# Two conditioned transformer layers with a bidirectional state-space scan and attention

A Trainium2 kernel in Tile, and a series of changes to it. Each change is traced through the code, then its result is given.

The kernel first runs `s5`: VectorE builds complex powers and tables in `params`, and a list of timed closures, sorted by time, interleaves table building, transposes on TensorE, modulation weights and a 95-step scan over the 96 chunk states. A GLU, a feed-forward layer, attention with rotary tables, a second feed-forward layer and a final normalisation follow, with matrix products made from high and low float32r halves. The `s5` phase draws most of its large buffers from the 14 `blk` slots of `blkp`, and its PSUM tiles, apart from `A8`, from `tp`, `b` and `ad`. Tile derives all waits from the accesses, and it grants the slots of one tag in the order of the first writes in the code.

## The inputs

The reference program's inputs, by name, type and shape:

~~~text
x: float32 [1, 512, 1024]
c: float32 [1, 1024]
ctx: float32 [1, 256, 1024]
c_ctx: float32 [1024]
ada_w: float32 [2, 1024, 6144]
ada_b: float32 [2, 6144]
norm_mix_g: float32 [2, 1024]
norm_ffn_g: float32 [2, 1024]
s5_a_re: float32 [1, 2, 64, 64]
s5_a_im: float32 [1, 2, 64, 64]
s5_log_dt: float32 [1, 2, 64]
s5_b_re: float32 [1, 2, 64, 64, 16]
s5_b_im: float32 [1, 2, 64, 64, 16]
s5_c_re: float32 [1, 2, 64, 16, 64]
s5_c_im: float32 [1, 2, 64, 16, 64]
s5_d: float32 [1, 1024]
s5_w_glu: float32 [1, 1024, 2048]
attn_w_qkv: float32 [1, 1024, 1536]
attn_q_g: float32 [1, 64]
attn_k_g: float32 [1, 64]
attn_w_o: float32 [1, 1024, 1024]
ffn_w1: float32 [2, 1024, 4096]
ffn_w2: float32 [2, 4096, 1024]
final_g: float32 [1024]
~~~

## The kernel

This version passes the check below. Parts that the changes do not touch are left out, as marked.

~~~python
import math
import numpy as np
from contextlib import ExitStack
import concourse.bass as bass
import concourse.tile as tile
from concourse import mybir
F32 = mybir.dt.float32
F32R = mybir.dt.float32r
I32 = mybir.dt.int32
AF = mybir.ActivationFunctionType
OP = mybir.AluOpType
PSUM = bass.MemoryType.PSUM
D = 1024
NL, NC_, NT = 512, 256, 768
EPS = 1e-6
SLOT = 2048
def f32(ap):
    return ap.bitcast(F32)
class Kern:
    def __init__(s, tc, A, out, dbg=None):
        s.tc, s.nc, s.A, s.out, s.dbg = tc, tc.nc, A, out, dbg
        s.V, s.S, s.P, s.T, s.G = tc.nc.vector, tc.nc.scalar, tc.nc.tensor, tc.nc.tensor, tc.nc.gpsimd
        s.dma = tc.nc.sync.dma_start
    def tt(s, o, a, b, op):
        return s.V.tensor_tensor(o, a, b, op=op)
    def ts(s, o, a, s1, op0, s2=None, op1=None):
        if op1 is None:
            return s.V.tensor_scalar(o, a, s1, None, op0=op0)
        return s.V.tensor_scalar(o, a, s1, s2, op0=op0, op1=op1)
    def stt(s, o, a, sc, b, op0, op1):
        return s.V.scalar_tensor_tensor(o, a, sc, b, op0=op0, op1=op1)
    def slot(s, shape, dt=F32, name="blk"):
        return s.blk.tile(shape, dt, name=name, tag="blk")
    def consts(s):
        c = s.cst
        A = s.A
        s.ident = c.tile([128, 128], F32, name="ident")
        s.cc = c.tile([128, 8, 2], F32, name="cc")
        s.dma(s.cc, A["cc"])
        s.dma(s.ident, A["ident"])
        s.abT = c.tile([128, 2, 48], F32, name="abT")
        s.gT = c.tile([128, 2, 2, 8], F32, name="gT")
        s.mod = c.tile([128, 2, 48, 2], F32, name="mod")
        s.gsc = c.tile([128, 2, 2, 8, 2], F32, name="gsc")
        s.eps = c.tile([128, 1], F32, name="eps")
        s.V.memset(s.eps, EPS)
        s.ones = c.tile([128, 128], F32R, name="ones")
        s.sil = c.tile([128, 8, 32], F32, name="sil")
        s.G.memset(s.sil, 0.0)
        sg = c.tile([128, 8, 2], F32, name="sg")
        s.S.activation(sg, s.cc, AF.Sigmoid)
        s.tt(s.sil[:, :, 0:2], s.cc, sg, OP.mult)
        on = s.m1.tile([128, 128], F32, name="on", tag="w4")
        s.G.memset(on, 1.0)
        s.S.activation(s.ones, on, AF.Copy)
    def ada_load(s, l, r, k, pool=None):
        t = pool.tile([128, SLOT], F32, name="adaw", bufs=2) if pool else s.slot([128, SLOT], name="adaw")
        s.dma(t, s.A["ada_w"][l, k * 128:(k + 1) * 128, r * 2048:(r + 1) * 2048])
        return t
    def ada_mm(s, acc, w, k):
        for q in range(4):
            s.T.matmul(acc[32 * q:32 * q + 32, :], s.sil[:, k, :], w[:, q * 512:(q + 1) * 512],
                       start=k == 0, stop=k == 7, tile_position=(0, 32 * q))
    def ada_fin(s, l, r, acc, stage_pool, psum, tag, ptag, on_pool=False):
        st = stage_pool.tile([128, 512], F32, name="adast", tag=tag) if tag else s.tmp("adast", (128, 512))
        s.S.activation(st, acc, AF.Copy)
        pt = psum.tile([128, 512], F32, name="adapt", tag=ptag, bufs=3 if tag is None else None)
        for b in range(4):
            s.T.transpose(pt[:, b * 128:(b + 1) * 128], st[:, b * 128:(b + 1) * 128], s.ident)
        if on_pool:
            s.S.activation(st, pt, AF.Copy)
            pt = st
        src = pt.rearrange("p (b q z) -> p q b z", b=4, q=4)
        i0 = r * 16
        for z in range(2):
            (s.G if on_pool else s.V).tensor_tensor(
                s.mod[:, l, i0:i0 + 16, z].rearrange("p (q b) -> p q b", q=4), src[:, :, :, z],
                s.abT[:, l, i0:i0 + 16].rearrange("p (q b) -> p q b", q=4), op=OP.add)
    def gain(s, l, which):
        sc = s.mod[:, l, (1 + 3 * which) * 8:(2 + 3 * which) * 8, :]
        for z in range(2):
            s.stt(s.gsc[:, l, which, :, z], sc[:, :, z], 1.0, s.gT[:, l, which, :], OP.add, OP.mult)
    def params(s, v):
        A = s.A
        n = [0]
        def new():
            n[0] += 1
            return v[:, n[0] - 1, :]
        are, aim, ldt = new(), new(), new()
        t1, t2, t3, q, w1, w2 = (new() for _ in range(6))
        ki = new().bitcast(I32)
        MAG = 12582912.0
        def expm1(x, em, P, t1, t2, t3, q, ki):
            s.ts(t1, x, -87.0, OP.max, 88.0, OP.min)
            yield
            s.ts(t2, t1, 1.4426950408889634, OP.mult, MAG, OP.add)
            yield
            s.ts(t2, t2, MAG, OP.subtract)
            yield
            s.stt(t1, t2, -0.693359375, t1, OP.mult, OP.add)
            s.ts(ki, t2, 127.0, OP.add, 8388608.0, OP.mult)
            yield
            s.stt(t1, t2, 2.12194440e-4, t1, OP.mult, OP.add)
            yield
            pw = f32(ki)
            s.ts(q, t1, 1.0 / 5040, OP.mult)
            s.ts(t3, pw, -1.0, OP.add)
            yield
            for c in (1.0 / 720, 1.0 / 120, 1.0 / 24, 1.0 / 6, 0.5, 1.0):
                s.stt(q, q, c, t1, OP.add, OP.mult)
                yield
            s.tt(q, q, pw, OP.mult)
            yield
            s.tt(em, q, t3, OP.add)
            s.tt(P, q, pw, OP.add)
            yield
        def sincos(th, sn, cm, t1, t2, q, cq, w1, w2):
            s.ts(t2, th, 1.0 / (2 * math.pi), OP.mult, MAG, OP.add)
            yield
            s.ts(t2, t2, MAG, OP.subtract)
            yield
            c1 = 6.28125
            c2 = 1.93500518798828125e-3
            c3 = 2 * math.pi - c1 - c2
            for c in (c1, c2, c3):
                s.stt(th, t2, -c, th, OP.mult, OP.add)
                yield
            s.ts(t1, th, 0.25, OP.mult)
            yield
            s.tt(t2, t1, t1, OP.mult)
            yield
            s.ts(q, t2, 1.0 / 362880, OP.mult)
            s.ts(cq, t2, -1.0 / 3628800, OP.mult)
            yield
            for c, d in ((-1.0 / 5040, 1.0 / 40320), (1.0 / 120, -1.0 / 720), (-1.0 / 6, 1.0 / 24)):
                s.stt(q, q, c, t2, OP.add, OP.mult)
                s.stt(cq, cq, d, t2, OP.add, OP.mult)
                yield
            s.stt(sn, q, 1.0, t1, OP.add, OP.mult)
            s.stt(cq, cq, -0.5, t2, OP.add, OP.mult)
            yield
            s.stt(w1, cq, 1.0, sn, OP.add, OP.mult)
            s.stt(w2, sn, -2.0, sn, OP.mult, OP.mult)
            yield
            s.ts(w1, w1, 2.0, OP.mult)
            yield
            s.stt(sn, w2, 1.0, w1, OP.add, OP.mult)
            s.stt(cm, w1, -2.0, w1, OP.mult, OP.mult)
            yield
            s.ts(sn, sn, 2.0, OP.mult)
            yield
        dt, em, mag, th = new(), new(), new(), new()
        k3 = new().bitcast(I32)
        u1, u2, u3, u4, u5 = (new() for _ in range(5))
        sn, cm, cq = new(), new(), new()
        den = new()
        for _ in expm1(ldt, em, dt, t1, t2, t3, q, ki):
            pass
        s.tt(th, dt, aim, OP.mult)
        s.tt(u5, dt, are, OP.mult)
        ga = expm1(u5, em, mag, u1, u2, u3, u4, k3)
        gb = sincos(th, sn, cm, t1, t2, q, cq, w1, w2)
        live = [ga, gb]
        while live:
            live = [g for g in live if next(g, g) is not g]
        s.tt(t1, are, are, OP.mult)
        s.tt(t2, aim, aim, OP.mult)
        s.tt(t1, t1, t2, OP.add)
        s.V.reciprocal(t3, t1)
        PW = s.slot([128, 2, 9, 64], name="pw")
        s.V.memset(PW[:, 0, 0, :], 1.0)
        s.V.memset(PW[:, 1, 0, :], 0.0)
        nr = new()
        s.tt(nr, mag, cm, OP.mult)
        s.tt(nr, nr, em, OP.add)
        s.ts(PW[:, 0, 1, :], nr, 1.0, OP.add)
        im = PW[:, 1, 1, :]
        s.tt(im, mag, sn, OP.mult)
        f = s.m1.tile([128, 3, 64], F32, name="fz")
        s.tt(t1, nr, are, OP.mult)
        s.tt(t2, im, aim, OP.mult)
        s.tt(u1, im, are, OP.mult)
        s.tt(u2, nr, aim, OP.mult)
        s.tt(t1, t1, t2, OP.add)
        s.tt(u1, u1, u2, OP.subtract)
        s.tt(f[:, 0, :], t1, t3, OP.mult)
        s.tt(f[:, 1, :], u1, t3, OP.mult)
        sc = s.m1.tile([128, 2, 8, 64], F32, name="sc8", tag="w4")
        def cmul(o_r, o_i, a_r, a_i, b_r, b_i, m):
            x, y = sc[:, 0, 0:m, :], sc[:, 1, 0:m, :]
            s.tt(x, a_i, b_i, OP.mult)
            s.tt(o_r, a_r, b_r, OP.mult)
            s.tt(y, a_i, b_r, OP.mult)
            s.tt(o_i, a_r, b_i, OP.mult)
            s.tt(o_r, o_r, x, OP.subtract)
            s.tt(o_i, o_i, y, OP.add)
        for lo in (1, 2, 4):
            b = [PW[:, z, lo:lo + 1, :].to_broadcast([128, lo, 64]) for z in range(2)]
            cmul(PW[:, 0, lo + 1:2 * lo + 1, :], PW[:, 1, lo + 1:2 * lo + 1, :],
                 PW[:, 0, 1:lo + 1, :], PW[:, 1, 1:lo + 1, :], b[0], b[1], lo)
        PG = s.slot([128, 3, 8, 64], name="pg")
        PE = s.slot([128, 3, 8, 64], name="pe")
        F, Bk = slice(0, 64), slice(64, 128)
        PI = s.slot([128, 2, 8, 64], name="pi")
        s.V.tensor_copy(PI[F], PW[F, :, 7::-1, :])
        s.V.tensor_copy(PI[Bk], PW[Bk, :, 0:8, :])
        b = [f[:, z:z + 1, :].to_broadcast([128, 8, 64]) for z in range(2)]
        cmul(PG[:, 0], PG[:, 1], PI[:, 0], PI[:, 1], b[0], b[1], 8)
        s.tt(PG[:, 2], PG[:, 0], PG[:, 1], OP.add)
        s.tt(PG[:, 1], PG[:, 1], PG[:, 0], OP.subtract)
        def late():
            s.A8 = s.ps1.tile([128, 4, 2, 64], F32, name="A8")
            s.S.activation(s.A8[:, 0], PW[:, 0, 8, :].unsqueeze(1).to_broadcast([128, 2, 64]), AF.Copy)
            s.S.activation(s.A8[:, 1, 0, :], PW[:, 1, 8, :], AF.Copy)
            s.S.activation(s.A8[:, 1, 1, :], PW[:, 1, 8, :], AF.Copy, scale=-1.0)
            s.S.activation(PE[F, 0:2], PW[F, :, 1:9, :], AF.Copy)
            s.S.activation(PE[Bk, 0:2], PW[Bk, :, 8:0:-1, :], AF.Copy)
            s.G.tensor_tensor(PE[:, 2], PE[:, 0], PE[:, 1], op=OP.add)
            s.G.tensor_tensor(PE[:, 1], PE[:, 1], PE[:, 0], op=OP.subtract)
        s.late = late
        s.PG, s.PE = PG, PE
    def prod(s, o_re, o_im, Pw, X, Xs, g0, n, conj, k1, eng):
        def tt(o, a, b, op):
            eng.tensor_tensor(o, a, b, op=op)
        def pw(i):
            return Pw[:, i, :, g0:g0 + n].rearrange("p j g -> p g j").unsqueeze(3).to_broadcast([128, n, 8, 16])
        def xx(ap):
            return ap[:, g0 * 16:(g0 + n) * 16].rearrange("p (g h) -> p g h", g=n).unsqueeze(2).to_broadcast([128, n, 8, 16])
        tt(k1, pw(0), xx(Xs), OP.mult)
        tt(o_im, pw(1), xx(X[:, 0, :]), OP.mult)
        tt(o_re, pw(2), xx(X[:, 1, :]), OP.mult)
        if conj:
            s.stt(o_im, k1, -1.0, o_im, OP.mult, OP.subtract)
        else:
            tt(o_im, k1, o_im, OP.add)
        tt(o_re, k1, o_re, OP.subtract)
    def s5(s):
        nc, tc, A = s.nc, s.tc, s.A
        ps = s.ps1
        F, Bk = slice(0, 64), slice(64, 128)
        ev = []
        def at(t, fn):
            ev.append((t, len(ev), fn))
        pv = s.slot([128, 32, 64], name="pv")
        s.dma(pv[:, 0:3, :], A["s5pk"])
        Bt = s.slot([128, 2, 1024], name="Bt")
        s.dma(Bt, A["sB"])
        big = s.reg1.tile([128, 2, 6144], F32, name="big", tag="big")
        big = [big[:, i] for i in range(2)]
        xv = [b[:, 0:4096].rearrange("p (j d) -> p j d", j=4) for b in big]
        hq = [b[:, 4096:6144].rearrange("p (g j h) -> p g j h", g=16, j=8) for b in big]
        for i in range(2):
            s.dma(xv[i][0:64], A["x"].rearrange("(c j) d -> c j d", j=8)[:, 4 * i:4 * i + 4, :])
            s.dma(xv[i][64:96], A["ctx"].rearrange("(c j) d -> c j d", j=8)[:, 4 * i:4 * i + 4, :])
        s.dma(s.abT, A["abT"])
        s.dma(s.gT, A["gT"])
        sel = s.m1.tile([128, 8, 128], F32, name="sel", tag="w4")
        s.dma(sel, A["sel"])
        dcol = s.m1.tile([128, 16], F32, name="dcol")
        s.dma(dcol, A["dq"])
        msk = s.m1.tile([128, 16], F32, name="msk")
        s.dma(msk, A["msk"])
        aw, acc = {}, {}
        def ada_ld(n):
            l, r, k = n // 24, n // 8 % 3, n % 8
            aw[n] = s.ada_load(l, r, k)
        def ada_go(n):
            l, r, k = n // 24, n // 8 % 3, n % 8
            if k == 0:
                acc[n // 8] = ps.tile([128, 512], F32, name="acc", tag="ad")
            s.ada_mm(acc[n // 8], aw.pop(n), k)
            if k == 7:
                s.ada_fin(l, r, acc[n // 8], s.m1, ps, "st", "tp", on_pool=n >= 8)
        for n in range(3):
            ada_ld(n)
        dd = s.m1.tile([128, 16, 16], F32, name="dd")
        s.G.tensor_tensor(dd, msk.unsqueeze(1).to_broadcast([128, 16, 16]), dcol.unsqueeze(2).to_broadcast([128, 16, 16]), op=OP.mult)
        ss = s.m1.tile([128, 8], F32, name="ss")
        rr = s.m1.tile([128, 8], F32, name="rr")
        for j in range(8):
            junk = s.m1.tile([128, 1024], F32, name="junk", tag="w4")
            s.S.activation(junk[0:96], xv[j // 4][0:96, j % 4, :], AF.Square, accum_out=ss[0:96, j:j + 1])
        s.S.activation(rr[0:96], ss[0:96], AF.Sqrt, scale=1.0 / D, bias=s.eps[0:96])
        s.params(pv)
        s.V.reciprocal(ss[0:96], rr[0:96])
        for q in range(2, 4):
            hq.append(s.slot([128, 16, 8, 16], name="hq"))
        for q in range(4):
            for j in range(8):
                src = xv[j // 4][0:96, j % 4, q * 256:(q + 1) * 256].rearrange("p (g h) -> p g h", g=16)
                s.S.activation(hq[q][0:96, :, j, :], src, AF.Copy, scale=ss[0:96, j:j + 1])
        sums = s.slot([128, 2, 1024], name="sums")
        s.tt(sums[:, 0, :], Bt[:, 0, :], Bt[:, 1, :], OP.add)
        Ct = [None]
        s.late()
        rep = s.m1.tile([128, 2, 2, 64], F32, name="rep")
        def ada0(n):
            ada_go(n)
            if n + 3 < 8:
                ada_ld(n + 3)
            if n == 7:
                mods()
        def mods():
            s.gain(0, 0)
            vec = s.m1.tile([128, 8, 2, 2], F32, name="vec")
            s.V.tensor_copy(vec[:, :, 0, :], s.gsc[:, 0, 0])
            s.V.tensor_copy(vec[:, :, 1, :], s.mod[:, 0, 0:8, :])
            pr = ps.tile([128, 8, 32], F32, name="pr", tag="tp")
            for g8 in range(8):
                s.T.matmul(pr[:, g8, :], sel[:, g8, :], vec.rearrange("p a b c -> p (a b c)"), start=True, stop=True)
            for a in range(2):
                for z in range(2):
                    s.V.tensor_copy(rep[:, a, z].rearrange("p (f g) -> p f g", g=8),
                                    pr.rearrange("p g (f a z) -> p a z f g", a=2, z=2)[:, a, z])
        def load_c():
            Ct[0] = s.slot([128, 2, 1024], name="Ct")
            s.dma(Ct[0], A["sC"])
            s.G.tensor_tensor(sums[:, 1, :], Ct[0][:, 0, :], Ct[0][:, 1, :], op=OP.add)
        for n in range(8):
            at(19 + 2.9 * n, lambda n=n: ada0(n))
        at(40.5, load_c)
        U = s.regU.tile([128, 64, 96], F32, name="U", tag="U")
        fB = s.slot([128, 2, 1024], name="fB")
        bS = [None]
        Gs = {}
        def u_part(q2):
            for g4 in (2 * q2, 2 * q2 + 1):
                pt = ps.tile([128, 4, 128], F32, name="ut", tag="tp")
                for i in range(4):
                    g = g4 * 4 + i
                    s.T.transpose(pt[:, i, 0:96], hq[g // 16][0:96, g % 16].rearrange("p j h -> p (j h)"), s.ident[0:96, 0:96])
                for i in range(4):
                    g = g4 * 4 + i
                    s.S.activation(U[:, g, 0:64], pt[:, i, 0:64], AF.Identity, scale=rep[:, 0, 0, g:g + 1], bias=rep[:, 1, 0, g:g + 1])
                gs = slice(4 * g4, 4 * g4 + 4)
                o = U[:, gs, 64:96]
                bc = [rep[:, a, 1, gs].unsqueeze(2).to_broadcast([128, 4, 32]) for a in range(2)]
                s.tt(o, pt[:, :, 64:96], bc[0], OP.mult)
                s.tt(o, o, bc[1], OP.add)
        def g_tab(b):
            g0 = 8 * b
            gp = s.slot([128, 2, 8, 8, 16], name="gp")
            k1 = s.m1.tile([128, 8, 8, 16], F32, name="k1", tag="w4")
            s.prod(gp[:, 0], gp[:, 1], s.PG, Bt, sums[:, 0, :], g0, 8, True, k1, s.V)
            for z in range(2):
                o = fB[:, z, g0 * 16:(g0 + 8) * 16].rearrange("p (g h) -> p g h", g=8)
                s.G.tensor_copy(o[F], gp[F, z, :, 7, :])
                s.G.tensor_copy(o[Bk], gp[Bk, z, :, 0, :])
            return gp
        def g_tr(b, gp):
            Gs[b] = s.slot([128, 8, 2, 128], name="Gs")
            for g2 in range(4):
                pt = ps.tile([128, 2, 2, 128], F32, name="gt", tag="tp")
                for i in range(2):
                    for z in range(2):
                        s.T.transpose(pt[:, i, z, :], gp[:, z, 2 * g2 + i].rearrange("p j h -> p (j h)"), s.ident)
                s.S.activation(Gs[b][:, 2 * g2:2 * g2 + 2], pt, AF.Copy)
        def b_mm(b):
            g0 = 8 * b
            if bS[0] is None:
                bS[0] = s.reg1.tile([128, 12288], F32, name="bS", tag="big").rearrange("p (z g t) -> p z g t", z=2, g=64)
                s.G.memset(bS[0][:, :, :, 0], 0.0)
            B = bS[0]
            for g4 in range(2):
                pb = ps.tile([128, 2, 4, 128], F32, name="pb", tag="b")
                for i in range(4):
                    gl = 4 * g4 + i
                    for z in range(2):
                        s.T.matmul(pb[:, z, i, 0:96], Gs[b][:, gl, z, :], U[:, g0 + gl, :], start=True, stop=True)
                gs = slice(g0 + 4 * g4, g0 + 4 * g4 + 4)
                s.S.activation(B[Bk, :, gs, 1:96], pb[Bk, :, :, 95:0:-1], AF.Copy)
                s.S.activation(B[F, :, gs, 1:33], pb[F, :, :, 64:96], AF.Copy)
                s.V.tensor_copy(B[F, :, gs, 33:96], pb[F, :, :, 0:63])
        gp = {}
        def tab(b):
            gp[b] = g_tab(b)
        for b, t in enumerate((28, 34, 40, 45, 53, 59, 66, 73)):
            at(t, lambda b=b: tab(b))
        for b, t in enumerate((34.1, 39.9, 52.8, 58, 65, 72, 79, 83)):
            at(t, lambda b=b: g_tr(b, gp.pop(b)))
        for b, t in enumerate((46, 47.5, 49, 50.5, 55, 61, 68, 75)):
            at(t, lambda b=b: u_part(b))
        for b, t in enumerate((52, 57, 63, 70, 77, 81, 85, 88)):
            at(t, lambda b=b: b_mm(b))
        for n in range(8, 40):
            t = 45.4 + (5 * (n - 8) if n < 16 else 40 + 3 * (n - 16))
            at(t, lambda n=n: ada_ld(n))
            at(t + 9, lambda n=n: ada_go(n))
        E, M = {}, {}
        def e_tab(b):
            E[b] = [s.slot([128, 16, 8, 16], name=f"e{z}") for z in range(2)]
            for hf in range(2):
                sl = slice(8 * hf, 8 * hf + 8)
                k1 = s.m1.tile([128, 8, 8, 16], F32, name="k1", tag="w4")
                s.prod(E[b][0][:, sl], E[b][1][:, sl], s.PE, Ct[0], sums[:, 1, :], 16 * b + 8 * hf, 8, False, k1, s.G)
        def k_mm(b):
            Tb = s.m1.tile([128, 4, 240], F32, name="Tb", tag="w4")
            for gl in range(4):
                pk = ps.tile([128, 2, 512], F32, name="pk", tag="b")
                gi = 4 * b + gl
                for part in range(3):
                    for z in range(2):
                        for q in range(4):
                            g = 4 * gi + q
                            ge = 4 * gl + q
                            m = 32 if q < 3 else 16
                            fb = fB[:, z, g * 16:g * 16 + m]
                            e = E[b][z]
                            o = pk[32 * q:32 * q + m]
                            if part == 0:
                                s.T.matmul(o[:, 0, 0:112], fb[F], e[F, ge, 0:7, :].rearrange("p j h -> p (j h)"),
                                           start=z == 0, stop=z == 1, tile_position=(0, 32 * q))
                            elif part == 1:
                                s.T.matmul(o[:, 1, 0:112], fb[Bk], e[Bk, ge, 1:8, :].rearrange("p j h -> p (j h)"),
                                           start=z == 0, stop=z == 1, tile_position=(64, 32 * q))
                            else:
                                s.T.matmul(o[:, 0, 112:128], fb, Ct[0][:, z, g * 16:(g + 1) * 16],
                                           start=z == 0, stop=z == 1, tile_position=(0, 32 * q))
                s.S.activation(Tb[0:112, gl, 128:240], pk[0:112, 0, 0:112], AF.Copy)
                s.S.activation(Tb[0:112, gl, 112:128], pk[0:112, 0, 112:128], AF.Copy)
                s.S.activation(Tb[0:112, gl, 0:112], pk[0:112, 1, 0:112], AF.Copy)
            s.G.tensor_tensor(Tb[0:112, :, 112:128], Tb[0:112, :, 112:128], dd[0:112, 4 * b:4 * b + 4, :], op=OP.add)
            M[b] = s.slot([128, 16, 128], name="Mb")
            for q in range(4):
                for jp in range(8):
                    s.dma(M[b][16 * jp:16 * jp + 16].rearrange("p (a q) n -> p q a n", q=4)[:, q],
                          Tb[32 * q:32 * q + 16, :, (7 - jp) * 16:(7 - jp) * 16 + 128])
        for b, (t, t2) in enumerate(((84, 107), (105, 152), (126, 171), (152, 175))):
            at(t, lambda b=b: e_tab(b))
            at(t2, lambda b=b: k_mm(b))
        def scan(t0, t1):
            B = bS[0]
            for t in range(t0, t1):
                u, w = s.A8[:, 2], s.A8[:, 3]
                v = s.m1.tile([128, 2, 64], F32, name="v", bufs=2)
                s.tt(u, s.A8[:, 0], B[:, :, :, t], OP.mult)
                s.tt(v, s.A8[:, 1], B[:, ::-1, :, t], OP.mult)
                s.tt(w, u, B[:, :, :, t + 1], OP.add)
                s.tt(B[:, :, :, t + 1], w, v, OP.add)
        for t in range(95):
            at(91 + t, lambda t=t: scan(t, t + 1))
        for _, _, fn in sorted(ev, key=lambda e: e[:2]):
            fn()
        B = bS[0]
        if s.dbg is not None and "S" in s.dbg:
            s.dma(s.dbg["S"], B)
        s.gain(0, 1)
        s.yT = []
        yg, py = {}, {}
        def intra(ft):
            py[ft] = ps.tile([128, 8, 128], F32, name="py", tag="b")
            for i in range(8):
                g = 8 * ft + i
                s.T.matmul(py[ft][0:96, i, :], U[:, g, :], M[g // 16][:, g % 16, :], start=i % 4 == 0, stop=False, skip_group_check=True)
        def inter(ft):
            Sb = s.slot([128, 2, 8, 96], name="Sb")
            gs = slice(8 * ft, 8 * ft + 8)
            s.S.activation(Sb[Bk], B[Bk, :, gs, 95::-1], AF.Copy)
            s.V.tensor_copy(Sb[F, :, :, 64:96], B[F, :, gs, 0:32])
            s.V.tensor_copy(Sb[F, :, :, 0:64], B[F, :, gs, 32:96])
            for i in range(8):
                g = 8 * ft + i
# ... lines 463 to 465 left out
            yg[ft] = s.m1.tile([128, 8, 8, 16], F32, name="yg", tag="w4")
# ... lines 467 to 470 left out
        def feat(ft):
            yt = s.slot([128, 2, NT], F32R, name="yT")
            for h in range(2):
                pt = ps.tile([128, 4, 128], F32, name="yt", tag="tp")
                for j in range(4):
                    s.T.transpose(pt[:, j, 0:96], yg[ft][0:96, 4 * h + j].rearrange("p g h -> p (g h)"), s.ident[0:96, 0:96])
                for a, b, o, n in ((0, 64, 256 * h, 64), (64, 96, 512 + 128 * h, 32)):
                    hi = yt[:, 0, o:o + 4 * n].rearrange("p (j c) -> p j c", j=4)
                    lo = yt[:, 1, o:o + 4 * n].rearrange("p (j c) -> p j c", j=4)
                    s.S.activation(hi, pt[:, :, a:b], AF.Copy)
                    s.tt(lo, pt[:, :, a:b], f32(hi), OP.subtract)
            s.yT.append(yt)
# ... lines 483 to 491 left out
    def w_specs(s):
        A = s.A
        L = []
        def col(w, c0):
            L.append((w[:, c0:c0 + 256].rearrange("(k p) n -> p k n", p=128), 8, 256))
        def row(w, r0, c0):
            L.append((w[r0:r0 + 512, c0:c0 + 512].rearrange("(k p) n -> p k n", p=128), 4, 512))
        def ffn(l):
            for hb in range(8):
                for h in range(2):
                    col(A["ffn_w1"][l], hb * 512 + h * 256)
                for h in range(2):
                    row(A["ffn_w2"][l], hb * 512, h * 512)
# ... lines 505 to 517 left out
    def w_load(s):
        i, hf = divmod(s.wn[0], 2)
        if i < len(s.wL):
            src, k, n = s.wL[i]
            t = s.r2.tile([128, k // 2, n], F32, name="wr", tag="wr", bufs=3)
            s.dma(t, src[:, hf * k // 2:(hf + 1) * k // 2, :])
            s.wraw[i, hf] = t
            s.wn[0] += 1
    def w_piece(s):
# ... lines 527 to 532 left out
        if p == 0:
            s.whl[i] = (s.r2.tile([128, k, n], F32R, name="wh", tag="wh", bufs=2),
                        s.r2.tile([128, k, n], F32R, name="wl", tag="wl", bufs=2))
# ... lines 536 to 544 left out
    def w_get(s):
        i = s.wuse
        while s.wn[1] < 4 * (i + 1):
            s.w_piece()
        s.wuse += 1
        return s.whl.pop(i)
    def w_tick(s, n):
        for _ in range(n):
            if s.wn[1] < 4 * (s.wuse + 1):
                s.w_piece()
    def mm3(s, ps, whi, wlo, rhs, K, cols):
        for k in range(K):
            r = rhs(k)
            for i, (w, z) in enumerate(((whi(k), 0), (whi(k), 1), (wlo(k), 0))):
                for a, b in cols:
                    s.T.matmul(ps[:, a:b], w, r[:, z, a:b], start=k == 0 and i == 0, stop=k == K - 1 and i == 2)
    def tmp(s, name, shape=(128, NT), dt=F32):
        return s.r2.tile(list(shape), dt, name=name, tag="tmp", bufs=5)
    def norm_feed(s, ft, cols):
# ... lines 564 to 569 left out
        if ft == 0:
            s.ss = s.ps.tile([128, 1024], F32, name="ss", tag="ss")
        def pe():
            for z, q in enumerate((hi, lo)):
                for a, b in cols:
                    s.T.matmul(s.ss[:, a:b], s.ones, q[:, a:b], start=ft == 0 and z == 0, stop=ft == 7 and z == 1)
        return pe
    def norm_fin(s, cols):
        n = cols[-1][1]
        s.rn = s.tmp("rn")
        s.rs = s.tmp("rs")
        s.S.activation(s.rs[:, 0:n], s.ss[:, 0:n], AF.Sqrt, scale=1.0 / D, bias=s.eps)
        s.V.reciprocal(s.rn[:, 0:n], s.rs[:, 0:n])
    def norm_apply(s, l, which, ft, cols):
        h = s.lp.tile([128, 2, NT], F32R, name="h", bufs=8)
        t = s.tmp("ht")
        for z, (a, b) in enumerate(cols):
            s.stt(t[:, a:b], s.xT[:, ft, a:b], s.gsc[:, l, which, ft, z:z + 1], s.rn[:, a:b], OP.mult, OP.mult)
            sh = s.mod[:, l, 24 * which + ft, z:z + 1]
            s.S.activation(h[:, 0, a:b], t[:, a:b], AF.Identity, bias=sh)
            s.stt(h[:, 1, a:b], t[:, a:b], sh, f32(h[:, 0, a:b]), OP.add, OP.subtract)
        return h
    def run_pe(s, keep=0):
        while len(s.later) > keep:
            s.later.pop(0)()
    def load_x(s):
        s.xT = s.r0.tile([128, 8, NT], F32, name="xT", tag="U")
        for jp in range(4):
# ... lines 598 to 600 left out
            for fh in range(2):
                p = s.ps.tile([128, 4, 2, 128], F32, name="xp", tag="mm", bufs=3)
# ... lines 603 to 610 left out
    def glu(s):
        cols = s.cols
        for i in range(4):
            za = []
            for part in range(2):
                hi, lo = s.w_get()
                for sub in range(2):
                    ft = 2 * i + sub
                    ps = s.ps.tile([128, 1024], F32, name="gl", tag="mm", bufs=3)
# ... lines 620 to 634 left out
    def ffn(s, l, cols, last):
# ... lines 636 to 638 left out
        for hb in range(8):
            h1 = []
            for half in range(2):
                hi, lo = s.w_get()
                for sub in range(2):
                    c = slice(sub * 128, sub * 128 + 128)
                    ps = s.ps.tile([128, 1024], F32, name="f1", tag="mm", bufs=3)
                    s.mm3(ps, lambda k: hi[:, k, c], lambda k: lo[:, k, c], lambda k: h[k], 8, cols)
                    t = s.tmp("t1")
                    u = s.lp.tile([128, 2, NT], F32R, name="h1", bufs=7)
# ... lines 649 to 656 left out
            for half in range(2):
                hi, lo = s.w_get()
                for sub in range(4):
                    ft = 4 * half + sub
                    c = slice(sub * 128, sub * 128 + 128)
                    ps = s.ps.tile([128, 1024], F32, name="f2", tag="mm", bufs=3)
                    s.mm3(ps, lambda k: hi[:, k, c], lambda k: lo[:, k, c], lambda k: h1[k], 4, cols)
                    s.run_pe(1)
                    for z, (a, b) in enumerate(cols):
                        s.stt(s.xT[:, ft, a:b], ps[:, a:b], s.mod[:, l, 40 + ft, z:z + 1], s.xT[:, ft, a:b], OP.mult, OP.add)
                    if hb == 7:
                        last(ft)
                    s.w_tick(1)
    def ada_more(s, hb):
        if hb == 0:
            s.am = s.ps.tile([128, 512], F32, name="am", tag="ss")
            s.amw = [s.ada_load(1, 2, k, pool=s.lp) for k in range(2)]
        for k in ((), (0,), (1,), (2,), (3,), (4, 5), (6, 7), ())[hb]:
            s.ada_mm(s.am, s.amw[k], k)
            if k + 2 < 8:
                s.amw.append(s.ada_load(1, 2, k + 2, pool=s.lp))
        if hb == 6:
            s.ada_fin(1, 2, s.am, s.r2, s.ps, None, "mm")
            for w in range(2):
                s.gain(1, w)
    def attn(s):
        A = s.A
        cols = s.cols
        s.norm_fin(cols)
        tcs = s.tmp("tcs", (128, 2, 4, 64))
        s.dma(tcs, A["rope"])
        qkg = s.lp0.tile([128, 2, 64], F32, name="qkg")
        s.dma(qkg, A["qkg"])
        CG = s.lp0.tile([128, 2, 4, 64], F32, name="CG")
        SG = s.lp0.tile([128, 2, 4, 64], F32, name="SG")
        for w in range(2):
            s.tt(CG[:, w], tcs[:, 0], qkg[:, w].unsqueeze(1).to_broadcast([128, 4, 64]), OP.mult)
            for hf in range(2):
                o = SG[:, w].rearrange("p t (a h d) -> p t a h d", a=2, h=2)[:, :, :, hf]
                i0 = tcs[:, 1].rearrange("p t (a h d) -> p t a h d", a=2, h=2)[:, :, :, hf]
                i1 = qkg[:, w].rearrange("p (a h d) -> p a h d", a=2, h=2)[:, :, 1 - hf].unsqueeze(1).to_broadcast([128, 4, 2, 16])
                s.tt(o, i0, i1, OP.mult)
        QS = {}
        KS = [s.lp0.tile([128, 4, NT], F32R, name=f"KS{z}") for z in range(2)]
        VS = s.lp0.tile([128, 6, 4, 128], F32R, name="VS")
        def head_post(ps, w, tt, sp):
            q = ps.rearrange("p (h d) -> p h d", h=4)
            sqt = s.tmp("sqt", (128, 256))
            r = s.r2.tile([128, 2, 4], F32, name="qr", tag="qr", bufs=4)
            s.S.activation(sqt, ps, AF.Square)
            s.V.tensor_reduce(r[:, 0], sqt.rearrange("p (h d) -> p h d", h=4), axis=mybir.AxisListType.X, op=OP.add)
            s.S.activation(r[:, 1], r[:, 0], AF.Sqrt, scale=1.0 / 64, bias=s.eps)
            s.V.reciprocal(r[:, 0], r[:, 1])
            o = s.tmp("qo", (128, 4, 64))
# ... lines 711 to 725 left out
        for ch in range(6):
            hi, lo = s.w_get()
            for tt in range(6 if ch < 2 else 4):
                ps = s.ps.tile([128, 1024], F32, name="qkv", tag="mm", bufs=3)
# ... lines 730 to 743 left out
                if w == 0 and tt == 0:
                    QS[ch - 2] = s.lp0.tile([128, 4, NL], F32R, name="QS", tag="QS", bufs=4)
# ... lines 746 to 758 left out
                def fin(sps=sps, w=w, tk=tk, ch=ch):
                    for z, sp in enumerate(sps):
                        p = s.ps.tile([128, 4, 128], F32, name="qT", tag="ss")
                        for hh in range(4):
                            s.T.transpose(p[:, hh], f32(sp[:, hh]).rearrange("p a d -> p (a d)"), s.ident)
                        if w == 0:
                            s.S.activation(QS[ch - 2][:, :, tk], p, AF.Copy)
                        else:
                            s.S.activation(KS[z][:, :, tk], p, AF.Copy)
# ... lines 768 to 771 left out
        OT = {}
        PT = {}
        st = {}
        def scores(u):
            hh, qt = divmod(u, 4)
            ps = s.ps.tile([128, 1024], F32, name="sc", tag="mm", bufs=3)
# ... lines 778 to 780 left out
            m = s.r2.tile([128, 2], F32, name="mx", tag="qr", bufs=4)
            s.V.reduce_max(m[:, 0:1], ps[:, 0:NT], axis=mybir.AxisListType.X)
            s.ts(m[:, 1:2], m[:, 0:1], -0.125, OP.mult)
            if qt == 0:
                st[hh] = s.r2.tile([128, 2, 4], F32, name="sm", tag="sm", bufs=2)
# ... lines 786 to 788 left out
        def trans(u):
            hh, qt = divmod(u, 4)
            p = PT.pop(u)
            if qt == 0:
                st[hh, "P"] = [s.lp.tile([128, 6, NL], F32R, name="PT", tag="PT", bufs=3) for _ in range(2)]
            pt = s.ps.tile([128, 1024], F32, name="pt", tag="mm", bufs=3)
            for kt in range(6):
                s.T.transpose(pt[:, kt * 128:(kt + 1) * 128], p[:, kt * 128:(kt + 1) * 128], s.ident)
            P = st[hh, "P"]
# ... lines 798 to 801 left out
        def av(hh):
            P = st.pop((hh, "P"))
            sm = st.pop(hh)
            ps = s.ps.tile([128, 1024], F32, name="av", tag="ss")
# ... lines 806 to 817 left out
            if hh % 4 == 0:
                OT[hh // 4] = s.lp.tile([128, 2, 2, NL], F32R, name="OT0") if hh == 0 else \
                    s.lp0.tile([128, 2, 2, NL], F32R, name="OT", tag="QS", bufs=4)
# ... lines 821 to 832 left out
        for ch in range(4):
            hi, lo = s.w_get()
            for sub in range(2):
                ft = 2 * ch + sub
                c = slice(sub * 128, sub * 128 + 128)
                ps = s.ps.tile([128, 1024], F32, name="wo", tag="mm", bufs=3)
# ... lines 839 to 844 left out
    def final(s):
        fg = s.lp.tile([128, 1024], F32, name="fg")
        s.dma(fg, s.A["fg"])
        ov = s.out.rearrange("(c j) d -> j c d", j=8)
        for tt in range(4):
            p = s.ps.tile([128, 1024], F32, name="fo", tag="mm", bufs=3)
            for ft in range(8):
                s.T.transpose(p[:, ft * 128:(ft + 1) * 128], s.xT[:, ft, tt * 128:tt * 128 + 128], s.ident)
            x = s.lp.tile([128, 2, 1024], F32, name="fx", bufs=2)
            r = s.r2.tile([128, 4], F32, name="fr", tag="qr", bufs=4)
            s.S.activation(x[:, 1], p, AF.Square, accum_out=r[:, 0:1])
            s.S.activation(r[:, 1:2], r[:, 0:1], AF.Sqrt, scale=1.0 / D, bias=s.eps)
            s.V.reciprocal(r[:, 2:3], r[:, 1:2])
            s.stt(x[:, 0], p, r[:, 2:3], fg, OP.mult, OP.mult)
            for jj in range(2):
                s.dma(ov[2 * tt + jj], x[64 * jj:64 * jj + 64, 0])
    def open_left(s, name, keep=False):
        if not keep and s.left:
            s.left.close()
        s.left = ExitStack()
        s.lp = s.left.enter_context(s.tc.tile_pool(name=name, bufs=1, reuse_waits="tile", side="left"))
class Tags:
    def __init__(s, pool, bufs):
        s.pool, s.b = pool, bufs
    def tile(s, shape, dt, name=None, tag=None, bufs=None):
        tag = tag or name
        return s.pool.tile(shape, dt, name=name, tag=tag, bufs=bufs or s.b.get(tag, 1))
def body(tc, A, out, dbg=None):
    with ExitStack() as ctx:
        k = Kern(tc, A, out, dbg)
        k.left = None
        k.cst = ctx.enter_context(tc.tile_pool(name="cst", bufs=1, side="left"))
        cb = ExitStack()
        k.blk = cb.enter_context(tc.tile_pool(name="blkp", bufs=14, side="left"))
        k.r0 = ctx.enter_context(tc.tile_pool(name="r0", bufs=1, reuse_waits="tile", side="right"))
        with ExitStack() as c1:
            k.regU = k.r0
            m1 = c1.enter_context(tc.tile_pool(name="m1", bufs=1, side="right"))
            k.reg1 = c1.enter_context(tc.tile_pool(name="reg1", bufs=1, side="right"))
            ps1 = c1.enter_context(tc.tile_pool(name="ps1", bufs=1, space=PSUM))
            k.m1 = Tags(m1, {"w4": 3})
            k.ps1 = Tags(ps1, {"tp": 2, "b": 2, "ad": 1})
            k.consts()
            k.s5()
        k.r2 = ctx.enter_context(tc.tile_pool(name="r2", bufs=1, reuse_waits="tile", side="right"))
        k.ps = ctx.enter_context(tc.tile_pool(name="ps2", bufs=1, space=PSUM, reuse_waits="tile"))
        k.cols = [(0, NL), (NL, NT)]
        k.later = []
        k.w_specs()
        k.load_x()
        k.glu()
        cb.close()
        def xdump(n):
            if dbg is not None and n in dbg:
                k.dma(dbg[n], k.xT)
        xdump("xT")
        def feed(cols):
            return lambda ft: k.later.append(k.norm_feed(ft, cols))
        k.open_left("ffn0")
        k.ffn(0, k.cols, feed(k.cols))
        k.run_pe()
        xdump("xT0")
        k.left.close()
        c3 = ExitStack()
        k.lp0 = c3.enter_context(tc.tile_pool(name="kqv", bufs=1, reuse_waits="tile", side="left"))
        k.attn()
        k.left.close()
        c3.close()
        k.left = None
        xdump("xT1")
        k.open_left("ffn1")
        k.ffn(1, k.cols[0:1], lambda ft: None)
        xdump("xT2")
        k.final()
        k.left.close()
def layout(inp):
    g = {k: np.asarray(v) for k, v in inp.items()}
    A = {}
# ... lines 923 to 928 left out
    def pg(a):
        return a[0].transpose(0, 2, 1).reshape(128, 64)
# ... lines 931 to 937 left out
    A["msk"] = np.tile(np.concatenate([np.eye(16), np.zeros((16, 16))], 0), (4, 1)).astype(np.float32)
# ... lines 939 to 955 left out
def kernel(**inputs):
    import concourse.bacc as bacc
    from concourse.bass_utils import run_bass_kernel_spmd
    A = layout(inputs)
    nc = bacc.Bacc("TRN2", target_bir_lowering=False, num_devices=1)
    aps = {k: nc.dram_tensor("in_" + k, v.shape, F32, kind="ExternalInput").ap() for k, v in A.items()}
    out = nc.dram_tensor("out0", (512, 1024), F32, kind="ExternalOutput").ap()
    with tile.TileContext(nc) as tc:
        body(tc, aps, out)
    r = run_bass_kernel_spmd(nc, [{"in_" + k: v for k, v in A.items()}], core_ids=[0])
    return r.results[0]["out0"].reshape(1, 512, 1024)
~~~

## The check

Each version is built for the chip and then run in the instruction-level simulator with its race detector on. The run must end, and the outputs must be finite and agree with the reference within bounds. A version can fail by a data race (a PSUM bank conflict among them), a semaphore race, a deadlock, NaN or inf, wrong values, a read of memory that it has not written, or a refusal by the build. The simulator fills memory that was never written with NaN and refuses most reads of bytes that still belong to an earlier tile. Tile gives a tile its slot at its first write; tiles of one tag take their slots in the order in which the code first writes them, while other ready work may be reordered; a deadlock over slots is found when the kernel is built.

## Change 1, to the kernel above

This one passes the check and is taken as given; later changes start from it.

~~~diff
--- before.py
+++ after.py
@@ -88,9 +88,9 @@
             return v[:, n[0] - 1, :]
         are, aim, ldt = new(), new(), new()
         t1, t2, t3, q, w1, w2 = (new() for _ in range(6))
-        ki = new().bitcast(I32)
+        ki, ki2 = new().bitcast(I32), new().bitcast(I32)
         MAG = 12582912.0
-        def expm1(x, em, P, t1, t2, t3, q, ki):
+        def expm1(x, em, P, t1, t2, t3, q, ki, ki2):
             s.ts(t1, x, -87.0, OP.max, 88.0, OP.min)
             yield
             s.ts(t2, t1, 1.4426950408889634, OP.mult, MAG, OP.add)
@@ -98,11 +98,12 @@
             s.ts(t2, t2, MAG, OP.subtract)
             yield
             s.stt(t1, t2, -0.693359375, t1, OP.mult, OP.add)
-            s.ts(ki, t2, 127.0, OP.add, 8388608.0, OP.mult)
+            s.ts(ki, t2, 127.0, OP.add)
             yield
             s.stt(t1, t2, 2.12194440e-4, t1, OP.mult, OP.add)
-            yield
-            pw = f32(ki)
+            s.ts(ki2, ki, 23, OP.logical_shift_left)
+            yield
+            pw = f32(ki2)
             s.ts(q, t1, 1.0 / 5040, OP.mult)
             s.ts(t3, pw, -1.0, OP.add)
             yield
@@ -150,15 +151,15 @@
             s.ts(sn, sn, 2.0, OP.mult)
             yield
         dt, em, mag, th = new(), new(), new(), new()
-        k3 = new().bitcast(I32)
+        k3, k4 = new().bitcast(I32), new().bitcast(I32)
         u1, u2, u3, u4, u5 = (new() for _ in range(5))
         sn, cm, cq = new(), new(), new()
         den = new()
-        for _ in expm1(ldt, em, dt, t1, t2, t3, q, ki):
+        for _ in expm1(ldt, em, dt, t1, t2, t3, q, ki, ki2):
             pass
         s.tt(th, dt, aim, OP.mult)
         s.tt(u5, dt, are, OP.mult)
-        ga = expm1(u5, em, mag, u1, u2, u3, u4, k3)
+        ga = expm1(u5, em, mag, u1, u2, u3, u4, k3, k4)
         gb = sincos(th, sn, cm, t1, t2, q, cq, w1, w2)
         live = [ga, gb]
         while live:
@@ -872,6 +873,7 @@
 def body(tc, A, out, dbg=None):
     with ExitStack() as ctx:
         k = Kern(tc, A, out, dbg)
+        ctx.enter_context(tc.manual_schedule())
         k.left = None
         k.cst = ctx.enter_context(tc.tile_pool(name="cst", bufs=1, side="left"))
         cb = ExitStack()
~~~

## Change 2, on top of change 1

~~~diff
--- before.py
+++ after.py
@@ -873,7 +873,7 @@
 def body(tc, A, out, dbg=None):
     with ExitStack() as ctx:
         k = Kern(tc, A, out, dbg)
-        ctx.enter_context(tc.manual_schedule())
+        pass
         k.left = None
         k.cst = ctx.enter_context(tc.tile_pool(name="cst", bufs=1, side="left"))
         cb = ExitStack()
~~~

The change replaces the `tc.manual_schedule()` line in `body` with `pass`, so that Tile's scheduler orders the instructions. Two things are to be checked: whether `bS` takes the `big` slot only after every read of `hq[0]` and `hq[1]`, and whether the 14 `blk` slots can always be granted in first-write order while other ready work is reordered.

`big` has one slot, and `hq[0]` and `hq[1]` are views of its columns 4096:6144. `u_part(q2)` reads `hq[g // 16]` for the eight groups from 8*q2, so `u_part(3)` at 50.5 holds the last accesses. `u_part(4)` at 55 reads `hq[2]`, a `blk` tile. `bS` is first written by the `memset` in `b_mm(0)` at 52. A tile's release depends on all its accessors, so that `memset` waits for those transposes under any reordering, and none of them needs `bS`.

`blk` slots go out in first-write order. In that order 14 tiles are live after `ada_ld(9)` at 50.4, and a last read precedes each next first write: `b_mm(0)` before `Gs[2]`, `g_tr(2)` before `gp[4]`, `ada_go(8)` before `ada_ld(10)`, `b_mm(1)` before `Gs[3]`, `g_tr(3)` before `gp[5]`, `ada_go(9)` before `ada_ld(11)`.

Take the earliest instruction not yet issued. No later tile can hold its slot, and every holder last read before it is freed, so at the first writes just listed at most 13 stay held. There that instruction can always get its `blk` slot, and likely the later first writes get theirs too.

Verdict: it passes the check.

Result: the version passed the check.

## Change 3, on top of change 1

~~~diff
--- before.py
+++ after.py
@@ -375,9 +375,9 @@
         gp = {}
         def tab(b):
             gp[b] = g_tab(b)
-        for b, t in enumerate((28, 34, 40, 45, 53, 59, 66, 73)):
+        for b, t in enumerate((28, 34, 39, 45, 53, 59, 66, 73)):
             at(t, lambda b=b: tab(b))
-        for b, t in enumerate((34.1, 39.9, 52.8, 58, 65, 72, 79, 83)):
+        for b, t in enumerate((34.1, 39.9, 53, 58, 65, 72, 79, 83)):
             at(t, lambda b=b: g_tr(b, gp.pop(b)))
         for b, t in enumerate((46, 47.5, 49, 50.5, 55, 61, 68, 75)):
             at(t, lambda b=b: u_part(b))
~~~

The change moves the event of `tab(2)` from 40 to 39 and that of `g_tr(2)` from 52.8 to 53. Two things are to be checked: whether `gp[2]` can get a `blk` slot when written ahead of `g_tr(1)`, and whether `gp[4]` can get one when `tab(4)`, also at 53 and registered earlier, is written ahead of `g_tr(2)`.

At 39 ten `blk` slots are held: `Bt`, `sums`, `pg`, `pe`, `fB`, `hq[2]`, `hq[3]`, `gp[1]`, `Gs[0]` and one `adaw`. `gp[2]` takes the eleventh. `ada_go(7)` at 39.3 frees one, and `g_tr(1)` takes `Gs[1]` and frees `gp[1]`, leaving ten. The first place holds.

`Ct`, `gp[3]` and the `adaw` tiles of 45.4 and 50.4 make 14; `b_mm(0)` at 52 frees `Gs[0]`. At 53 the sort key `e[:2]` puts `tab(4)` first, by registration, so `gp[4]` takes the fourteenth slot. `g_tr(2)` then needs one for `Gs[2]`. Its transposes for `g2` = 0 and 1 fill both `tp` slots, and the ScalarE copies that would empty them wait for `Gs[2]`. The transposes for `g2` = 2 wait for a `tp` slot.

Under `manual_schedule` TensorE runs in written order, so behind them stand the rest of the reads of `gp[2]`, then `ada_go(8)`, `ada_go(9)`, `b_mm(1)`, `g_tr(3)`, `g_tr(4)`, the reads of `hq` and `k_mm`. `tab(5)` to `tab(7)` and `e_tab`, which end `Bt`, `pg`, `sums` and `pe`, need slots queued behind `Gs[2]`. No holder can leave, and the circle is closed.

Verdict: it deadlocks.

Result: the version deadlocked.

~~~text
DeadlockException: Deadlock detected!
Tile gt_608 (needed by I-609, InstMatmult from kernel.py::357) is waiting for a slot of tag 'tp' of pool 'ps1' (bufs=2); all of that tag's slots are held by gt_596, gt_602.
Tile Gs_595 (needed by I-601, InstActivation from kernel.py::358) is waiting for a slot of tag 'blk' of pool 'blkp' (bufs=14); all of that tag's slots are held by Bt_96, Ct_452, Gs_427, adaw_466, adaw_534, fB_298, gp_385, gp_455, gp_584, hq_252, hq_253, pe_239, pg_238, sums_286.
If the tiles on a line above must be live at the same time, raise bufs= for their tag or give some of them another tag.
  line 965, in kernel: with tile.TileContext(nc) as tc:
~~~

## Change 4, on top of change 1

~~~diff
--- before.py
+++ after.py
@@ -80,13 +80,15 @@
         sc = s.mod[:, l, (1 + 3 * which) * 8:(2 + 3 * which) * 8, :]
         for z in range(2):
             s.stt(s.gsc[:, l, which, :, z], sc[:, :, z], 1.0, s.gT[:, l, which, :], OP.add, OP.mult)
-    def params(s, v):
+    def params(s):
         A = s.A
+        v = s.slot([128, 32, 64], name="pv")
         n = [0]
         def new():
             n[0] += 1
             return v[:, n[0] - 1, :]
         are, aim, ldt = new(), new(), new()
+        s.dma(v[:, 0:3, :], A["s5pk"])
         t1, t2, t3, q, w1, w2 = (new() for _ in range(6))
         ki, ki2 = new().bitcast(I32), new().bitcast(I32)
         MAG = 12582912.0
@@ -203,22 +205,20 @@
         PE = s.slot([128, 3, 8, 64], name="pe")
         F, Bk = slice(0, 64), slice(64, 128)
         PI = s.slot([128, 2, 8, 64], name="pi")
-        s.V.tensor_copy(PI[F], PW[F, :, 7::-1, :])
+        s.S.activation(PI[F], PW[F, :, 7::-1, :], AF.Copy)
         s.V.tensor_copy(PI[Bk], PW[Bk, :, 0:8, :])
         b = [f[:, z:z + 1, :].to_broadcast([128, 8, 64]) for z in range(2)]
         cmul(PG[:, 0], PG[:, 1], PI[:, 0], PI[:, 1], b[0], b[1], 8)
         s.tt(PG[:, 2], PG[:, 0], PG[:, 1], OP.add)
         s.tt(PG[:, 1], PG[:, 1], PG[:, 0], OP.subtract)
-        def late():
-            s.A8 = s.ps1.tile([128, 4, 2, 64], F32, name="A8")
-            s.S.activation(s.A8[:, 0], PW[:, 0, 8, :].unsqueeze(1).to_broadcast([128, 2, 64]), AF.Copy)
-            s.S.activation(s.A8[:, 1, 0, :], PW[:, 1, 8, :], AF.Copy)
-            s.S.activation(s.A8[:, 1, 1, :], PW[:, 1, 8, :], AF.Copy, scale=-1.0)
-            s.S.activation(PE[F, 0:2], PW[F, :, 1:9, :], AF.Copy)
-            s.S.activation(PE[Bk, 0:2], PW[Bk, :, 8:0:-1, :], AF.Copy)
-            s.G.tensor_tensor(PE[:, 2], PE[:, 0], PE[:, 1], op=OP.add)
-            s.G.tensor_tensor(PE[:, 1], PE[:, 1], PE[:, 0], op=OP.subtract)
-        s.late = late
+        s.A8 = s.ps1.tile([128, 4, 2, 64], F32, name="A8")
+        s.S.activation(s.A8[:, 0], PW[:, 0, 8, :].unsqueeze(1).to_broadcast([128, 2, 64]), AF.Copy)
+        s.S.activation(s.A8[:, 1, 0, :], PW[:, 1, 8, :], AF.Copy)
+        s.S.activation(s.A8[:, 1, 1, :], PW[:, 1, 8, :], AF.Copy, scale=-1.0)
+        s.S.activation(PE[F, 0:2], PW[F, :, 1:9, :], AF.Copy)
+        s.S.activation(PE[Bk, 0:2], PW[Bk, :, 8:0:-1, :], AF.Copy)
+        s.G.tensor_tensor(PE[:, 2], PE[:, 0], PE[:, 1], op=OP.add)
+        s.G.tensor_tensor(PE[:, 1], PE[:, 1], PE[:, 0], op=OP.subtract)
         s.PG, s.PE = PG, PE
     def prod(s, o_re, o_im, Pw, X, Xs, g0, n, conj, k1, eng):
         def tt(o, a, b, op):
@@ -242,8 +242,7 @@
         ev = []
         def at(t, fn):
             ev.append((t, len(ev), fn))
-        pv = s.slot([128, 32, 64], name="pv")
-        s.dma(pv[:, 0:3, :], A["s5pk"])
+        s.params()
         Bt = s.slot([128, 2, 1024], name="Bt")
         s.dma(Bt, A["sB"])
         big = s.reg1.tile([128, 2, 6144], F32, name="big", tag="big")
@@ -282,7 +281,6 @@
             junk = s.m1.tile([128, 1024], F32, name="junk", tag="w4")
             s.S.activation(junk[0:96], xv[j // 4][0:96, j % 4, :], AF.Square, accum_out=ss[0:96, j:j + 1])
         s.S.activation(rr[0:96], ss[0:96], AF.Sqrt, scale=1.0 / D, bias=s.eps[0:96])
-        s.params(pv)
         s.V.reciprocal(ss[0:96], rr[0:96])
         for q in range(2, 4):
             hq.append(s.slot([128, 16, 8, 16], name="hq"))
@@ -293,7 +291,6 @@
         sums = s.slot([128, 2, 1024], name="sums")
         s.tt(sums[:, 0, :], Bt[:, 0, :], Bt[:, 1, :], OP.add)
         Ct = [None]
-        s.late()
         rep = s.m1.tile([128, 2, 2, 64], F32, name="rep")
         def ada0(n):
             ada_go(n)
@@ -318,8 +315,8 @@
             s.dma(Ct[0], A["sC"])
             s.G.tensor_tensor(sums[:, 1, :], Ct[0][:, 0, :], Ct[0][:, 1, :], op=OP.add)
         for n in range(8):
-            at(19 + 2.9 * n, lambda n=n: ada0(n))
-        at(40.5, load_c)
+            at(22 + 3 * n, lambda n=n: ada0(n))
+        at(77, load_c)
         U = s.regU.tile([128, 64, 96], F32, name="U", tag="U")
         fB = s.slot([128, 2, 1024], name="fB")
         bS = [None]
@@ -370,21 +367,21 @@
                         s.T.matmul(pb[:, z, i, 0:96], Gs[b][:, gl, z, :], U[:, g0 + gl, :], start=True, stop=True)
                 gs = slice(g0 + 4 * g4, g0 + 4 * g4 + 4)
                 s.S.activation(B[Bk, :, gs, 1:96], pb[Bk, :, :, 95:0:-1], AF.Copy)
-                s.S.activation(B[F, :, gs, 1:33], pb[F, :, :, 64:96], AF.Copy)
+                s.V.tensor_copy(B[F, :, gs, 1:33], pb[F, :, :, 64:96])
                 s.V.tensor_copy(B[F, :, gs, 33:96], pb[F, :, :, 0:63])
         gp = {}
         def tab(b):
             gp[b] = g_tab(b)
-        for b, t in enumerate((28, 34, 40, 45, 53, 59, 66, 73)):
+        for b, t in enumerate((28, 34, 40, 45.5, 60, 65.5, 71, 76.5)):
             at(t, lambda b=b: tab(b))
-        for b, t in enumerate((34.1, 39.9, 52.8, 58, 65, 72, 79, 83)):
+        for b, t in enumerate((34.1, 40.1, 58, 63, 68, 74, 80, 84)):
             at(t, lambda b=b: g_tr(b, gp.pop(b)))
-        for b, t in enumerate((46, 47.5, 49, 50.5, 55, 61, 68, 75)):
+        for b, t in enumerate((47, 49.5, 52, 54.5, 60.1, 65.6, 71.1, 76.6)):
             at(t, lambda b=b: u_part(b))
-        for b, t in enumerate((52, 57, 63, 70, 77, 81, 85, 88)):
+        for b, t in enumerate((57, 62, 67, 72, 78, 83, 88, 92)):
             at(t, lambda b=b: b_mm(b))
         for n in range(8, 40):
-            t = 45.4 + (5 * (n - 8) if n < 16 else 40 + 3 * (n - 16))
+            t = 45.4 + 3 * (n - 8)
             at(t, lambda n=n: ada_ld(n))
             at(t + 9, lambda n=n: ada_go(n))
         E, M = {}, {}
@@ -426,7 +423,7 @@
                 for jp in range(8):
                     s.dma(M[b][16 * jp:16 * jp + 16].rearrange("p (a q) n -> p q a n", q=4)[:, q],
                           Tb[32 * q:32 * q + 16, :, (7 - jp) * 16:(7 - jp) * 16 + 128])
-        for b, (t, t2) in enumerate(((84, 107), (105, 152), (126, 171), (152, 175))):
+        for b, (t, t2) in enumerate(((82, 106), (103, 152), (124, 173), (152, 180))):
             at(t, lambda b=b: e_tab(b))
             at(t2, lambda b=b: k_mm(b))
         def scan(t0, t1):
@@ -438,14 +435,15 @@
                 s.tt(v, s.A8[:, 1], B[:, ::-1, :, t], OP.mult)
                 s.tt(w, u, B[:, :, :, t + 1], OP.add)
                 s.tt(B[:, :, :, t + 1], w, v, OP.add)
-        for t in range(95):
-            at(91 + t, lambda t=t: scan(t, t + 1))
+        at(100, lambda: scan(0, 95))
         for _, _, fn in sorted(ev, key=lambda e: e[:2]):
             fn()
         B = bS[0]
         if s.dbg is not None and "S" in s.dbg:
             s.dma(s.dbg["S"], B)
         s.gain(0, 1)
+        for w in range(2):
+            s.gain(1, w)
         s.yT = []
         yg, py = {}, {}
         def intra(ft):
~~~

The change moves `params` to the start of `s5`, inlines `late`, shifts copies between engines, retimes events, makes `scan` one event and adds `gain(1, w)` calls after the event loop. Two things are to be checked: whether the new written order lets every `blk` tile get a slot under `manual_schedule`, and whether all columns of `mod` that `gain(1, w)` reads are written by then.

After `params`, nine `blk` tiles are held when the events start: `pg`, `pe`, `Bt`, three `adaw`, `hq[2]`, `hq[3]` and `sums`. `ada_ld(10)` at 51.4 brings the count to 14. `ada_go(8)` is registered ahead of `ada_ld(11)` at 54.4; `b_mm(0)` at 57 precedes `Gs[2]`, `g_tr(2)` precedes `gp[4]`, `b_mm(1)` precedes `Gs[3]`, and `g_tr(3)` precedes `gp[5]`. `u_part(5)` at 65.6 frees `hq[2]`, `tab(7)` at 76.5 ends `Bt` and `pg`, `u_part(7)` at 76.6 frees `hq[3]`, and the `gp` and `Gs` tiles end with `g_tr` and `b_mm`, so the later `load_c` and `e_tab` fit. The first place holds.

`ada_fin(l, r, ...)` fills columns 16*r to 16*r+15 of `mod` for layer `l`. The events cover n = 0..39, with `l` = n // 24 and `r` = n // 8 % 3, so layer 1 receives only `r` = 0 and 1, columns 0..31. The third group comes from `ada_more`, which uses `s.ps`, a pool that `body` opens after `s5`.

The new `s.gain(1, 0)` reads columns 8:16, which are written. `s.gain(1, 1)` reads `(1 + 3 * which) * 8` onward, columns 32:40, which are not. The simulator refuses this read. The gain made here is not meant to last, since `ada_more` computes both gains again, but the read itself is the fault.

Verdict: it reads memory that it has not written, or goes out of bounds.

Result: the version read memory that it had not written, or went out of bounds.

~~~text
RuntimeError: Attempt to read data for sbuf tensor mod_81 (id: 10) accessed memory that's uninitialized
~~~
